# A change to a kernel

A Trainium2 kernel in Tile for eight cores. Each change is traced through the code before it is run; then its result is given, and at the end why.

## The inputs

From the reference program:

~~~python
D_MODEL = 1024
BATCH = 1
SEQ = 512
DEPTH = 1
GRID_W = 64
HEAD_DIM = 64
NA_HEADS = 8
NA_WIN_H = 8
NA_WIN_W = 16
GQA_HEADS = 8
GQA_KV_HEADS = 2
Q_BLOCK = 128
ROPE_THETA = 10000.0
PEER_HEADS = 8
PEER_NKEYS = 128
PEER_EXPERTS = PEER_NKEYS * PEER_NKEYS
PEER_QDIM = 256
PEER_HALF = PEER_QDIM // 2
PEER_TOPK = 16
PEER_CHUNK = 128
EPS = 1e-6
NA_WIDTH = NA_HEADS * HEAD_DIM
GQA_Q_WIDTH = GQA_HEADS * HEAD_DIM
GQA_KV_WIDTH = GQA_KV_HEADS * HEAD_DIM
IN_SPLITS = (NA_WIDTH, NA_WIDTH, NA_WIDTH, GQA_Q_WIDTH, GQA_KV_WIDTH, GQA_KV_WIDTH, D_MODEL, D_MODEL)
IN_WIDTH = sum(IN_SPLITS)
IN_SPLIT_POINTS = tuple(int(p) for p in np.cumsum(IN_SPLITS)[:-1])
kernel_name = "hybrid_natten_gqa_peer_encoder"
_drawn_inputs = setup_float32
def setup_float32(seed: int = 0) -> dict:
    key = jax.random.key(0)
    ks = jax.random.split(key, 16)
    f32 = jnp.float32
    nrm = lambda k, shape, scale: jax.random.normal(k, shape, f32) * scale
    return {
        "x": nrm(ks[0], (BATCH, SEQ, D_MODEL), 1.0),
        "norm1_g": 1.0 + nrm(ks[1], (DEPTH, D_MODEL), 0.1),
        "w_in": nrm(ks[2], (DEPTH, D_MODEL, IN_WIDTH), D_MODEL ** -0.5),
        "na_rpb": nrm(ks[3], (DEPTH, NA_HEADS, 2 * NA_WIN_H - 1, 2 * NA_WIN_W - 1), 0.5),
        "gqa_q_norm_g": 1.0 + nrm(ks[4], (DEPTH, HEAD_DIM), 0.1),
        "gqa_k_norm_g": 1.0 + nrm(ks[5], (DEPTH, HEAD_DIM), 0.1),
        "w_proj_a": nrm(ks[6], (DEPTH, NA_WIDTH, D_MODEL), NA_WIDTH ** -0.5),
        "w_proj_b": nrm(ks[7], (DEPTH, GQA_Q_WIDTH, D_MODEL), GQA_Q_WIDTH ** -0.5),
        "w_out": nrm(ks[8], (DEPTH, D_MODEL, D_MODEL), D_MODEL ** -0.5),
        "norm2_g": 1.0 + nrm(ks[9], (DEPTH, D_MODEL), 0.1),
        "peer_w_q": nrm(ks[10], (DEPTH, D_MODEL, PEER_HEADS * PEER_QDIM), D_MODEL ** -0.5),
        "peer_sub_keys": nrm(ks[11], (DEPTH, PEER_HEADS, 2, PEER_NKEYS, PEER_HALF), PEER_HALF ** -0.5),
        "peer_u": nrm(ks[12], (DEPTH, PEER_EXPERTS, D_MODEL), D_MODEL ** -0.5),
        "peer_v": nrm(ks[13], (DEPTH, PEER_EXPERTS, D_MODEL), PEER_HEADS ** -0.5),
        "norm_f_g": 1.0 + nrm(ks[14], (D_MODEL,), 0.1),
    }
def setup_float32(seed=0):
    import zlib
    import numpy as np
    out = dict(_drawn_inputs(seed))
    spreads = {}
    factors = {'gqa_q_norm_g': 4.656, 'gqa_k_norm_g': 4.395}
    for name, (base, spread) in spreads.items():
        noise = np.random.default_rng([zlib.crc32(name.encode()), seed]).standard_normal(out[name].shape)
        drawn = base * np.exp(spread * noise) if base else spread * noise
        out[name] = jnp.asarray(drawn.astype(out[name].dtype))
    for name, factor in factors.items():
        out[name] = (out[name] * factor).astype(out[name].dtype)
    return out
def setup_inputs():
    return {k: jnp.asarray(v).astype(jnp.bfloat16) for k, v in setup_float32(0).items()}
~~~

## The kernel

This version passes the check below. Parts that the changes do not touch are left out, as marked.

~~~python
import numpy as np
import ml_dtypes
from concourse import mybir
import concourse.bass as bass
from concourse.kernels.custom_comms.mesh import tile_mesh_alltoall_device, tile_mesh_allgather_device
BF = mybir.dt.bfloat16
F32 = mybir.dt.float32
U32 = mybir.dt.uint32
I32 = mybir.dt.int32
SYNC = mybir.DependencyInfo(mybir.DependencyClass.Sync, mybir.DependencyReason.DATA)
ALL = [list(range(8))]
A8 = ("core_a", "core_b", "hbm")
ACT = mybir.ActivationFunctionType
OP = mybir.AluOpType
AX = mybir.AxisListType
NEG = -1e30
EPS = 1e-6
def input_shard_spec():
    return {
        "na_rpb": (None, A8, None, None),
        "peer_w_q": (None, None, A8),
        "peer_sub_keys": (None, A8, None, None, None),
    }
def _tables():
    bf = ml_dtypes.bfloat16
    inv = 10000.0 ** (-np.arange(16, dtype=np.float32) / 16)
    t = np.arange(512)
    ang = np.stack([(t // 64)[:, None] * inv, (t % 64)[:, None] * inv], 1).astype(np.float32)
    cos, sin = np.cos(ang), np.sin(ang)
    c = np.stack([cos, cos], 2).reshape(512, 64)
    s = np.stack([-sin, sin], 2).reshape(512, 64)
    rope = np.stack([c, s], 1).reshape(4, 128, 2, 64).transpose(1, 2, 0, 3)
    q = np.arange(64)
    st = np.clip(q - 8, 0, 48)
    win = (q[None, :] >= st[:, None]) & (q[None, :] < st[:, None] + 16)
    msk = np.where(win, 0.0, NEG).astype(np.float32)
    msk = np.concatenate([msk[::-1], msk[::-1]], 0)
    xch = np.kron(np.eye(2, dtype=np.float32), np.eye(64, dtype=np.float32)[::-1])
    iota = np.broadcast_to(np.arange(128, dtype=np.float32), (128, 128))
    cb = np.concatenate([np.eye(128, dtype=np.float32), np.ones((128, 128), np.float32), iota, msk, xch, np.tile(np.eye(16, dtype=np.float32), (8, 1)), np.tile(np.eye(4, dtype=np.float32), (32, 1))], 1)
    return np.ascontiguousarray(rope, dtype=np.float32), cb.astype(bf)
def kernel(tc, ins, outs):
    nc = tc.nc
    V, S, T, P = nc.vector, nc.scalar, nc.tensor, nc.gpsimd
    rope_np, cb_np = _tables()
    rope_d = nc.inline_tensor(rope_np, name="ropetab")
    cb_d = nc.inline_tensor(cb_np, name="cbtab")
    pid = nc.sync.partition_id()
    kvo = (pid // 4) * 64
    with (
        tc.sbuf_pool(name="sb", bufs=1) as sb,
        tc.psum_pool(name="ps", bufs=1) as ps,
        tc.tile_pool(name="dr", bufs=1, space=bass.MemoryType.DRAM) as dr,
        tc.manual_schedule(),
    ):
        esz = {BF: 2, F32: 4, U32: 4, I32: 4}
        MX = {}
        cur = {"k": 0, "a": 0, "w": 0, "q": 0, "u": 0}
        K0 = 16384
        base = {"k": 0, "t": K0, "u": K0 + 32768, "q": K0 + 65536, "w": K0 + 98304, "a": K0 + 131072}
        def mk(name, shape, dt, reg, at=None):
            n = int(np.prod(shape[1:])) * esz[dt]
            n = (n + 31) // 32 * 32
            if at is None:
                at = cur[reg]
                cur[reg] += n
            MX[reg] = max(MX.get(reg, (0, '')), (at + n, name))
            return sb.tile(shape, dt, name=name, tag=name, offset=base[reg] + at)
        def mt(name):
            return ps.tile([128, 1024], BF, name=name, tag="mm", bufs=6)
        def tp(name):
            return ps.tile([128, 1024], BF, name=name, tag="tp", bufs=2)
        def mm(name):
            return ps.tile([128, 512], F32, name=name, tag="mm", bufs=6)
        def bcast(ap, shape):
            return ap.to_broadcast(shape)
        cb = mk("cb", [128, 596], BF, "k")
        ident, ones, iota, wmask, xchg = cb[:, 0:128], cb[:, 128:256], cb[:, 256:384], cb[:, 384:448], cb[:, 448:576]
        seld = (cb[:, 576:592], cb[:, 592:596])
        gro = mk("gro", [24, 128], BF, "k")
        gcol = mk("gcol", [128, 24], F32, "k")
        g1f, g2f, gff = gcol[:, 0:8], gcol[:, 8:16], gcol[:, 16:24]
        iou = mk("iou", [128, 128], U32, "k")
        code = mk("code", [128, 80], U32, "k")
        keys = mk("keys", [128, 2, 128], BF, "k")
        KT = mk("KT", [128, 2, 128], BF, "k")
        x1T = mk("x1T", [128, 8, 64], F32, "k")
        xownT = mk("xownT", [128, 8, 64], BF, "k")
        xown = mk("xown", [64, 1024], BF, "k")
        x = mk("x", [128, 4, 1024], BF, "a")
        xT = mk("xT", [128, 8, 512], BF, "a")
        wr = mk("wr", [128, 8, 640], BF, "a")
        whi = mk("whi", [128, 8, 128], BF, "a")
        xgT = mk("xgT", [128, 8, 512], BF, "a")
        wlo = mk("wlo", [128, 8, 128], BF, "a")
        ropet = mk("ropet", [128, 2, 4, 64], F32, "a")
        gqk = mk("gqk", [128, 2, 64], BF, "a")
        ropeC = mk("ropeC", [128, 4, 2, 64], F32, "a")
        ropeS = mk("ropeS", [128, 4, 2, 64], F32, "a")
        T2 = mk("T2", [128, 14, 64], BF, "a")
        zrow = mk("zrow", [128, 128], BF, "a")
        wab = mk("wab", [128, 8, 1024], BF, "w")
        wout = mk("wout", [128, 8, 1024], BF, "w")
        un = [mk(f"un{i}", [128, 4, 1024], BF, "u") for i in range(4)]
        uT = sb.tile([128, 8, 2048], BF, name="uT", tag="uT", offset=base["t"])
        wq = mk("wq", [128, 8, 256], BF, "q")
        epst = mk("epst", [128, 1], F32, "k")
        zd = dr.tile([15, 128], BF, name="zd")
        xin = ins["x"][0].rearrange("(a p) d -> p a d", p=128)
        w_in = ins["w_in"][0].rearrange("(n p) c -> p n c", p=128)
        def expert_rows(name, i):
            return ins[name][0, bass.ds(pid * 2048 + i * 512, 512), :].rearrange("(i p) d -> p i d", p=128)
        D = nc.sync.dma_start
        def wload(lo, n, off):
            D(out=wr[:, :, lo:lo + n], in_=w_in[:, :, bass.ds(off, n)])
        gains = [ins["norm1_g"][0], ins["norm2_g"][0], ins["norm_f_g"]]
        def gload(j):
            D(out=gro[j * 8:j * 8 + 8, :], in_=gains[j].rearrange("(n p) -> n p", p=128))
        D(out=x[:, 0, :], in_=xin[:, 0, :])
        D(out=cb[:], in_=cb_d[:, :])
        D(out=x[:, 1, :], in_=xin[:, 1, :])
        for j in range(3):
            gload(j)
        for a in range(2, 4):
            D(out=x[:, a, :], in_=xin[:, a, :])
        wload(128, 64, pid * 64 + 1536)
        wload(192, 64, kvo + 2048)
        D(out=ropet[:], in_=rope_d[:, :, :, :])
        for j, g in enumerate(("gqa_q_norm_g", "gqa_k_norm_g")):
            D(out=gqk[:, j, :], in_=ins[g][0:1, :].to_broadcast([128, 64]))
        P.memset(zrow[0:15, :], NEG)
        D(out=zrow[0:15, 48:79], in_=ins["na_rpb"][0, 0])
        wload(0, 64, pid * 64)
        wload(64, 64, pid * 64 + 512)
        D(out=zd[:, :], in_=zrow[0:15, :])
        wload(256, 64, kvo + 2176)
        wload(320, 64, pid * 64 + 1024)
        for rr in range(2):
            z0 = zd[1 - rr:15 - rr, :]
            D(out=T2[64 * rr:64 * rr + 64, :, :], in_=bass.AP(z0.tensor, z0.offset, [[1, 64], [128, 14], [1, 64]]))
        wload(384, 256, pid * 256 + 2304)
        wo_in = ins["w_out"][0].rearrange("(n p) d -> p n d", p=128)
        D(out=wab[0:64], in_=ins["w_proj_a"][0].rearrange("(r p) d -> p r d", p=64))
        D(out=wab[64:128], in_=ins["w_proj_b"][0].rearrange("(r p) d -> p r d", p=64))
        D(out=xown[:], in_=ins["x"][0, bass.ds(pid * 64, 64), :])
        D(out=keys[:], in_=ins["peer_sub_keys"][0, 0].rearrange("p n c -> n p c"))
        for j in range(2):
            D(out=wout[:, :, j * 512:(j + 1) * 512], in_=wo_in[:, :, j * 512:(j + 1) * 512])
        D(out=wq[:], in_=ins["peer_w_q"][0].rearrange("(n p) c -> p n c", p=128))
        LNEXP = "natural_log_exp_and_others"
        def rsqrt(out, in_, scale=1.0):
            S.activation(out, in_, ACT.Ln, bias=epst[:], scale=scale)
            S.activation(out, out, ACT.Exp, scale=-0.5)
        junk = mk("junk", [128, 512], BF, "k")
        V.memset(junk[:], 0.0)
        jn = [0]
        def warm(n):
            jn[0] += 1
            z = mm(f"warm{jn[0]}")
            for _ in range(n):
                T.matmul(z[:], lhsT=junk[:, 0:128], rhs=junk[:], start=True, stop=True)
        P.memset(epst[:], EPS)
        S.preload_act_table_set(LNEXP)
        P.iota(iou[:], [[1, 128]], base=0, channel_multiplier=0)
        P.iota(code[:, 0:64], [[16, 8], [1, 8]], base=0, channel_multiplier=0)
        P.iota(code[:, 64:72], [[1, 8]], base=8, channel_multiplier=0)
        P.iota(code[:, 72:80], [[16, 8]], base=128, channel_multiplier=0)
        ssq = mk("ssq", [128, 4], F32, "k")
        sqj = mk("sqj", [128, 1024], BF, "t", at=0)
        rstd = mk("rstd", [128, 4], F32, "k")
        vv = mk("vv", [128, 8], F32, "k")
        vt_ = mk("vt_", [128, 8], F32, "k")
        Rb = mk("Rb", [128, 512], F32, "a")
        warm(6)
        def x_t(a, t):
            for n in range(8):
                T.transpose(t[:, n * 128:(n + 1) * 128], x[:, a, n * 128:(n + 1) * 128], ident)
            V.tensor_copy(xT[:, :, a * 128:(a + 1) * 128], t[:].rearrange("p (n t) -> p n t", n=8))
        def ssum(a):
            S.activation(sqj[:], x[:, a, :], ACT.Square, accum_out=ssq[:, a:a + 1])
        def w_split(n):
            if n % 3 == 2:
                P.tensor_scalar(whi[:, n, :], wr[:, n, 128:256], g1f[:, n:n + 1], None, OP.mult)
            else:
                S.activation(whi[:, n, :], wr[:, n, 128:256], ACT.Copy, scale=g1f[:, n:n + 1])
            V.scalar_tensor_tensor(wlo[:, n, :], wr[:, n, 128:256], g1f[:, n:n + 1], whi[:, n, :], OP.mult, OP.subtract)
        def xgs(n):
            V.tensor_scalar(xgT[:, n, :], xT[:, n, :], g1f[:, n:n + 1], None, OP.mult)
        x_t(0, tp("xt0"))
        x_t(1, tp("xt1"))
        gtp = mt("gtp")
        T.transpose(gtp[:, 0:24], gro[:], ident[0:24, 0:24])
        V.tensor_copy(gcol[:], gtp[:, 0:24])
        x_t(2, mt("xt2"))
        x_t(3, mt("xt3"))
        for a in range(4):
            ssum(a)
        warm(4)
        for n in range(8):
            w_split(n)
        CS = [128, 4, 64]
        for j in range(2):
            P.tensor_tensor(ropeC[:, :, j, :], ropet[:, 0], gqk[:, j, :].unsqueeze(1).to_broadcast(CS), OP.mult)
        for h in range(2):
            for j in range(2):
                P.tensor_tensor(
                    ropeS[:, :, j, :].rearrange("p a (s h i) -> p a s h i", s=2, h=2)[:, :, :, h, :],
                    ropet[:, 1].rearrange("p a (s h i) -> p a s h i", s=2, h=2)[:, :, :, h, :],
                    gqk[:, j, :].rearrange("p (s h i) -> p s h i", s=2, h=2)[:, :, 1 - h, :].unsqueeze(1).to_broadcast([128, 4, 2, 16]), OP.mult)
        T2f = T2[:].rearrange("p x w -> p (x w)")
        Vt = mk("Vt", [128, 4, 128], BF, "a")
        qk32 = mk("qk32", [128, 4, 2, 64], F32, "a")
        sq32 = mk("sq32", [128, 8, 64], F32, "a", at=0)
        kn = mk("kn", [128, 4, 64], F32, "a", at=2048)
        t1 = mk("t1", [128, 4, 2, 64], F32, "a", at=4096)
        t2 = mk("t2", [128, 4, 2, 64], F32, "a", at=6144)
        ms = mk("ms", [128, 4, 2], F32, "k")
        xn = mk("xn", [128, 8, 512], BF, "t", at=2048)
        rq = mk("rq", [128, 4], F32, "k")
        r2 = mk("r2", [128, 4], F32, "k")
        qkaT = mk("qkaT", [128, 2, 512], BF, "a")
        qaT, kaT = qkaT[64:128, 0, :], qkaT[64:128, 1, :]
        sendY = mk("sendY", [128, 8, 64], BF, "a")
        sendG = mk("sendG", [128, 8, 128], BF, "a")
        X1 = mk("X1", [128, 4, 2, 64], BF, "a")
        X2 = mk("X2", [128, 4, 2, 64], BF, "a")
        X3 = mk("X3", [128, 4, 64], BF, "a")
        nat = [mm(f"nat{a}") for a in range(4)]
        def nat_mm(a, n):
            for w, st, sp in ((whi, n == 0, False), (wlo, False, n == 7)):
                T.matmul(nat[a][:, 0:128], lhsT=xT[:, n, a * 128:(a + 1) * 128], rhs=w[:, n, :], start=st, stop=sp)
        for n in range(8):
            for a in range(3):
                nat_mm(a, n)
        for n in range(8):
            nat_mm(3, n)
        def nat_out(a):
            S.copy(qk32[:, a].rearrange("p j d -> p (j d)"), nat[a][:, 0:128])
        def nat_sq(h):
            S.activation(sq32[:, 4 * h:4 * h + 4], qk32[:, 2 * h:2 * h + 2].rearrange("p a j d -> p (a j) d"), ACT.Square)
        def rope_c(h):
            a2 = slice(2 * h, 2 * h + 2)
            V.tensor_tensor(t1[:, a2], qk32[:, a2], ropeC[:, a2], OP.mult)
        def rope_s(eng, h, k):
            a2 = slice(2 * h, 2 * h + 2)
            v = [z[:, a2].rearrange("p a j (s h i) -> p (a j s) h i", s=2, h=2) for z in (t2, qk32, ropeS)]
            eng.tensor_tensor(v[0][:, :, k, :], v[1][:, :, 1 - k, :], v[2][:, :, k, :], OP.mult)
        def rope_add(h):
            a2 = slice(2 * h, 2 * h + 2)
            V.tensor_tensor(t1[:, a2], t1[:, a2], t2[:, a2], OP.add)
        def ms_sum(h):
            V.tensor_reduce(ms[:, 2 * h:2 * h + 2, :].rearrange("p a j -> p (a j)"), sq32[:, 4 * h:4 * h + 4], AX.X, OP.add)
        rsqrt(rstd[:], ssq[:], 1.0 / 1024)
        for n in range(5, 8):
            S.activation(xgT[:, n, :], xT[:, n, :], ACT.Copy, scale=g1f[:, n:n + 1])
        for a in range(3):
            nat_out(a)
        nat_sq(0)
        nat_out(3)
        nat_sq(1)
        for n in range(5):
            xgs(n)
        rsb = mk("rsb", [128, 2, 4], BF, "k")
        V.tensor_copy(rsb[:, 0], rstd[:])
        V.tensor_tensor(rsb[:, 1], rstd[:], rsb[:, 0], OP.subtract)
        rbp = mm("rbp")
        for a in range(4):
            for h in range(2):
                T.matmul(rbp[:, a * 128:(a + 1) * 128], lhsT=rsb[:, h, a:a + 1].to_broadcast([128, 128]), rhs=ident, start=(h == 0), stop=(h == 1))
        V.scalar_tensor_tensor(r2[:], rstd[:], 1.0 / 64, rstd[:], OP.mult, OP.mult)
        rope_c(0)
        ms_sum(0)
        rope_s(P, 0, 0)
        rope_s(P, 0, 1)
        rope_add(0)
        rope_s(P, 1, 0)
        P.tensor_tensor(T2[:], T2[:], wmask.unsqueeze(1).to_broadcast([128, 14, 64]), OP.add)
        rope_c(1)
        ms_sum(1)
        rope_s(V, 1, 1)
        V.tensor_tensor(ms[:], ms[:], r2[:].unsqueeze(2).to_broadcast([128, 4, 2]), OP.mult)
        rsqrt(ms[:], ms[:])
        rope_add(1)
        V.tensor_tensor(ms[:], ms[:], rstd[:].unsqueeze(2).to_broadcast([128, 4, 2]), OP.mult)
        S.copy(Rb[:], rbp[:])
        S.copy(X1[:, :, 0, :], t1[:, :, 0, :])
        V.tensor_tensor(kn[:], t1[:, :, 1, :], ms[:, :, 1:2].to_broadcast([128, 4, 64]), OP.mult)
        V.tensor_copy(X2[:, :, 0, :], kn[:])
        P.tensor_tensor(X1[:, :, 1, :], t1[:, :, 0, :], X1[:, :, 0, :], OP.subtract)
        V.tensor_copy(X2[:, :, 1, :], X2[:, :, 0, :])
        V.tensor_tensor(X3[:], kn[:], X2[:, :, 0, :], OP.subtract)
        for n in range(8):
            P.tensor_tensor(xn[:, n, :], xgT[:, n, :], Rb[:], OP.mult)
        V.tensor_scalar(rq[:], ms[:, :, 0], 0.125, None, OP.mult)
        pq = mm("pqk")
        for n in range(8):
            T.matmul(pq[:], lhsT=wr[:, n, 0:128], rhs=xgT[:, n, :], start=(n == 0), stop=(n == 7))
        vps = {}
        def v_proj(h, lo=0, hi=16):
            if lo == 0:
                vps[h] = ps.tile([128, 512], F32, name=f"vps{h}", tag="tp", bufs=2)
            z = vps[h]
            for an in range(lo, hi):
                    a, n = 2 * h + an // 8, an % 8
                    T.matmul(z[:, (a % 2) * 128:(a % 2 + 1) * 128], lhsT=xgT[:, n, a * 128:(a + 1) * 128], rhs=wr[:, n, 256:384], start=(n == 0), stop=(n == 7))
        def v_out(h):
            for a in (2 * h, 2 * h + 1):
                S.activation(Vt[:, a, :], vps[h][:, (a % 2) * 128:(a % 2 + 1) * 128], ACT.Copy, scale=rstd[:, a:a + 1])
        X1T = mk("X1T", [128, 512], BF, "a")
        X2T = mk("X2T", [128, 512], BF, "a")
        X3T = mk("X3T", [64, 512], BF, "a")
        Pm = [mk(f"Pm{i}", [128, 4, 512], BF, "q", at=8192 + i * 4096) for i in range(2)]
        PT = [mk(f"PT{i}", [128, 4, 4, 128], BF, "a", at=8192 + i * 4096) for i in range(2)]
        nmx = mk("nmx", [128, 2, 4], F32, "k")
        sm = mk("sm", [128, 4, 2], F32, "k")
        yn = mk("yn", [128, 4, 128], BF, "a", at=26624)
        spt = {}
        def scores(j, ats=(0, 1)):
            js = slice(j * 128, (j + 1) * 128)
            for at in ats:
                spt[at, j] = mm(f"s{at}{j}")
            if 0 in ats:
                T.matmul(spt[0, j][:], lhsT=qaT[:, js], rhs=kaT, start=True, stop=False)
            if 1 in ats:
                T.matmul(spt[1, j][:], lhsT=X1T[0:64, js], rhs=X3T[:], start=True, stop=False)
                T.matmul(spt[1, j][:], lhsT=X1T[:, js], rhs=X2T[:], start=False, stop=True)
            if 0 in ats:
                T.matmul(spt[0, j][:], lhsT=xchg, rhs=T2f[:, (6 - 2 * j) * 64:(14 - 2 * j) * 64], start=False, stop=True)
        def smax(at, j):
            V.tensor_reduce(nmx[:, at, j:j + 1], spt[at, j][:], AX.X, OP.max, negate=True)
            if at == 1:
                V.tensor_tensor(nmx[:, 1, j:j + 1], nmx[:, 1, j:j + 1], rq[:, j:j + 1], OP.mult)
        def sexp(at, j):
            S.activation(Pm[at][:, j, :], spt[at, j][:], ACT.Exp, bias=nmx[:, at, j:j + 1], scale=rq[:, j:j + 1] if at else 1.0, accum_out=sm[:, j, at:at + 1])
        def ptr(at, j0, nj, ev):
            t = mt(f"pt{at}{j0}")
            for j in range(nj):
                for k in range(4):
                    T.transpose(t[:, (j * 4 + k) * 128:(j * 4 + k + 1) * 128], Pm[at][:, j0 + j, k * 128:(k + 1) * 128], ident)
            ev(PT[at][:, j0:j0 + nj].rearrange("p j k q -> p (j k q)"), t[:, 0:nj * 512])
        def av(at, py, js):
            for j in js:
                for k in range(4):
                    T.matmul(py[:, j * 64:j * 64 + 64], lhsT=PT[at][:, j, k, :], rhs=Vt[:, k, 64 - at * 64:128 - at * 64], start=(k == 0), stop=(k == 3))
        def norm_y(at, py):
            V.tensor_tensor(yn[:, :, at * 64:at * 64 + 64], py[:, 0:256].rearrange("p (j d) -> p j d", d=64),
                            sm[:, :, at:at + 1].to_broadcast([128, 4, 64]), OP.mult)
        uev = [0]
        def u_tile(i, eng, pool=tp):
            t = pool(f"ut{i}")
            for n in range(8):
                T.transpose(t[:, n * 128:(n + 1) * 128], un[i // 4][:, i % 4, n * 128:(n + 1) * 128], ident)
            (S.copy if eng else V.tensor_copy)(uT[:, :, i * 128:(i + 1) * 128], t[:].rearrange("p (n e) -> p n e", n=8))
        def gate_mm(gi, pg, lo=0, hi=8):
            for n in range(lo, hi):
                last = T.matmul(pg[:], lhsT=wr[:, n, 384 + gi * 128:512 + gi * 128], rhs=xn[:, n, :], start=(n == 0), stop=(n == 7))
            return last
        def gate_tanh(gi, pg):
            return S.activation(sendG[:, :, gi * 64:64 + gi * 64], pg[:].rearrange("p (s t) -> p s t", s=8), ACT.Tanh, scale=0.5)
        v_proj(0)
        v_proj(1, 0, 4)
        tx2 = mt("tx2")
        tx3 = mt("tx3")
        tx1 = mt("tx1")
        for a in range(4):
            T.transpose(tx1[:, a * 128:(a + 1) * 128], X1[:, a].rearrange("p j d -> p (j d)"), ident)
        for a in range(4):
            T.transpose(tx2[:, a * 128:(a + 1) * 128], X2[:, a].rearrange("p j d -> p (j d)"), ident)
        for a in range(4):
            T.transpose(tx3[0:64, a * 128:(a + 1) * 128], X3[:, a], ident)
        v_proj(1, 4, 16)
        V.scalar_tensor_tensor(qaT, pq[0:64, :], 0.125, Rb[0:64, :], OP.mult, OP.mult)
        V.tensor_copy(X1T[:], tx1[:, 0:512])
        S.copy(X2T[:], tx2[:, 0:512])
        V.tensor_copy(X3T[:], tx3[0:64, 0:512])
        V.tensor_tensor(kaT, pq[64:128, :], Rb[64:128, :], OP.mult)
        v_out(0)
        v_out(1)
        scores(0, (1,))
        scores(1, (1,))
        smax(1, 0)
        sexp(1, 0)
        smax(1, 1)
        sexp(1, 1)
        scores(0, (0,))
        scores(1, (0,))
        smax(0, 0)
        sexp(0, 0)
        scores(2)
        smax(0, 1)
        sexp(0, 1)
        smax(1, 2)
        sexp(1, 2)
        scores(3)
        smax(0, 2)
        sexp(0, 2)
        smax(1, 3)
        sexp(1, 3)
        smax(0, 3)
        sexp(0, 3)
        S.preload_act_table(ACT.Tanh)
        ptr(1, 0, 2, V.tensor_copy)
        ptr(0, 0, 2, V.tensor_copy)
        pg0 = mm("pg0")
        gate_mm(0, pg0, 0, 1)
        ptr(1, 2, 2, V.tensor_copy)
        gate_mm(0, pg0, 1, 3)
        ptr(0, 2, 2, V.tensor_copy)
        V.reciprocal(sm[:], sm[:])
        py1 = mm("py1")
        py0 = mm("py0")
        gate_mm(0, pg0, 3, 4)
        av(0, py0, (0, 1))
        av(1, py1, range(4))
        norm_y(1, py1)
        av(0, py0, (2, 3))
        norm_y(0, py0)
        gate_mm(0, pg0, 4, 8)
        pg1 = mm("pg1")
        t = tp("yt")
        for j in range(4):
            T.transpose(t[:, j * 128:(j + 1) * 128], yn[:, j, :], ident)
        V.tensor_copy(sendY[:], t[:, 0:512].rearrange("p (s t) -> p s t", s=8))
        gating = gate_mm(1, pg1, 0, 2)
        gate_mm(1, pg1, 2, 8)
        gate_tanh(0, pg0)
        gated = gate_tanh(1, pg1)
        recvY = mk("recvY", [128, 8, 64], BF, "a", at=4096)
        recvG = mk("recvG", [128, 8, 128], BF, "a", at=5120)
        with tc.collective(replica_groups=ALL, shared_outs=[recvY[:], recvG[:]], sems=2) as cc:
            incs = [cc.remote_dma_broadcast_einops(o[:], i[:], remote_sem=q, rearrange="R P S F -> S P R F")
                    for o, i, q in ((recvY, sendY, cc.sems[0]), (recvG, sendG, cc.sems[1]))]
            for o, q, n in zip((recvY, recvG), cc.sems, incs):
                cc.wait_inc(q, n, acquire=[o[:]])
        for i, sl, after in ((0, slice(0, 2), gating), (0, slice(2, 4), gated), (1, slice(0, 4), None), (2, slice(0, 2), None)):
            l1 = D(out=un[i][:, sl], in_=expert_rows("peer_u", i)[:, sl])
            if after is not None:
                tc.add_manual_dep(l1.ins, after.ins.name, SYNC, reason="load order")
        S.preload_act_table_set(LNEXP)
        cur["a"] = 40960
        m1 = mk("m1", [128, 2, 256], F32, "a")
        m2 = mk("m2", [128, 2, 256], F32, "a")
        mT = mk("mT", [128, 8, 64], BF, "a")
        for h in range(2):
            pa, pb = mm(f"pa{h}"), mm(f"pb{h}")
            hs = slice(4 * h, 4 * h + 4)
            for n in range(4):
                for r in range(8):
                    for pz, lo in ((pa, 0), (pb, 64)):
                        T.matmul(pz[:, n * 64:(n + 1) * 64], lhsT=wab[lo:lo + 64, r, (4 * h + n) * 128:(4 * h + n + 1) * 128], rhs=recvY[lo:lo + 64, r, :], start=(r == 0), stop=(r == 7))
            V.scalar_tensor_tensor(m1[:, h].rearrange("p (r t) -> p r t", r=2), recvG[:, 2 * h:2 * h + 2, :], 1.0, pa[:, 0:256].rearrange("p (r t) -> p r t", r=2), OP.add, OP.mult)
            V.scalar_tensor_tensor(m2[:, h].rearrange("p (r t) -> p r t", r=2), recvG[:, 4 + 2 * h:6 + 2 * h, :], 1.0, pb[:, 0:256].rearrange("p (r t) -> p r t", r=2), OP.add, OP.mult)
            V.tensor_tensor(mT[:, hs].rearrange("p r t -> p (r t)"), m1[:, h], m2[:, h], OP.add)
        t = mt("xo")
        for n in range(8):
            T.transpose(t[:, n * 64:(n + 1) * 64], xown[:, n * 128:(n + 1) * 128], ident[0:64, 0:64])
        S.copy(xownT[:].rearrange("p n t -> p (n t)"), t[:, 0:512])
        t = mt("kt")
        for k in range(2):
            T.transpose(t[:, k * 128:(k + 1) * 128], keys[:, k, :], ident)
        S.copy(KT[:].rearrange("p k n -> p (k n)"), t[:, 0:256])
        sqb = mk("sqb", [128, 8, 64], BF, "a")
        x1g = mk("x1g", [128, 8, 64], F32, "a")
        pss = mm("pss")
        pxs = [mm(f"px{h}") for h in range(2)]
        def px_mm(h, k0):
            for n in range(4):
                for k in range(k0, k0 + 4):
                    T.matmul(pxs[h][:, n * 64:(n + 1) * 64], lhsT=wout[:, k, (4 * h + n) * 128:(4 * h + n + 1) * 128], rhs=mT[:, k, :], start=(n == 0 and k == 0), stop=(n == 3 and k == 7))
        u_tile(0, 1, mt)
        px_mm(0, 0)
        px_mm(1, 0)
        u_tile(1, 1, mt)
        for h in range(2):
            hs = slice(4 * h, 4 * h + 4)
# ... lines 476 to 491 left out
        for i in range(2, 6):
            u_tile(i, (i + 1) % 2, mt)
        xg = mk("xg", [128, 8, 8, 64], BF, "a", at=0)
        xgh = [xg[:, :, 4 * h:4 * h + 4, :].rearrange("p r n t -> p r (n t)") for h in range(2)]
# ... lines 496 to 500 left out
        tc.add_manual_dep(l2.ins, normed.ins.name, SYNC, reason="load order")
        D(out=un[3][:], in_=expert_rows("peer_u", 3))
        for i in range(6, 10):
            u_tile(i, (i + 1) % 2, mt)
        NG = 20
        DC = [(20, 12), (32, 16), (48, 16)]
        NT = (12, 32)
# ... lines 508 to 514 left out
        qT = mk("qT", [128, 2, 4, 128], BF, "a")
        pqq = [mm(f"pq{p}") for p in range(2)]
        for h in range(2):
            for p in range(2):
# ... lines 519 to 526 left out
        def own_rows(b):
            for h in range(2):
                pxb = mm(f"pxb{b}{h}")
                for n in range(4):
                    T.matmul(pxb[:, n * 128:(n + 1) * 128], lhsT=x1rep[b][:, 4 * h + n, :], rhs=ident, start=True, stop=True)
                S.copy(xnb[b][:, h * 512:(h + 1) * 512], pxb[:])
        own_rows(0)
        act = mk("act", [128, 16, 352], BF, "a", at=8192)
        def rt(name, shape, dt):
            return mk(name, shape, dt, "a")
# ... lines 537 to 557 left out
        def key_scores(ch):
            psc = pscs[ch] = mm(f"psc{ch}")
            for m in range(2):
                for p in range(2):
                    g = m * 2 + p
                    T.matmul(psc[:, g * 128:(g + 1) * 128], lhsT=qT[:, p, 2 * ch + m], rhs=KT[:, p, :], start=True, stop=True)
        def top_keys(ch):
            d = rtt[ch]
            sc, tmp, v = d["sc"], d["tmp"], d["v16"]
            scf = sc[:].bitcast(F32)
            V.scalar_tensor_tensor(sc[:], pscs[ch][:].bitcast(U32).rearrange("p (g n) -> p g n", g=4), 0xFFFFFF80,
                                   iou[:].unsqueeze(1).to_broadcast([128, 4, 128]), OP.bitwise_and, OP.bitwise_or)
            for g in range(4):
                V.max(v[:, g, 0:8], scf[:, g, :])
            for g in range(4):
                V.match_replace(tmp[:, g, :], v[:, g, 0:8], scf[:, g, :], -3e38)
            for g in range(4):
                V.max(v[:, g, 8:16], tmp[:, g, :])
# ... lines 576 to 599 left out
        def pairs_tanh(ch):
            d = rtt[ch]
            S.activation(d["th"][:], d["dif"][:], ACT.Tanh, scale=0.5)
        def decode(ch):
            d = rtt[ch]
# ... lines 605 to 620 left out
        def idx_out(ch):
            d = rtt[ch]
            t = tp(f"ix{ch}")
            ms_ = (1,) if ch == 0 else (0, 1)
            for q in range(3):
# ... lines 626 to 639 left out
        GB = [(0, 16), (16, 4)]
# ... lines 641 to 644 left out
        def split_rows():
            V.tensor_copy(jg[:].rearrange("p h (q k) -> p q h k", q=3), rtt[0]["ijg"][0:32, 1].rearrange("p q (h k) -> p q h k", h=4))
        def send_idx0():
            d = rtt[0]
            with tc.collective(replica_groups=ALL, shared_outs=[xq[0][:], xq[1][:], d["idx"][:]], sems=3) as cc:
                incs = [cc.remote_dma_broadcast_einops(xq[0][:], d["ijg"][:, 0].rearrange("p q k -> p (q k)"), remote_sem=cc.sems[0], rearrange="R (a S t) f -> S (R a t) f", sizes=dict(a=4, t=4)),
                        cc.remote_dma_broadcast_einops(xq[1][:], jg[:], remote_sem=cc.sems[1], rearrange="R (S t) h f -> S (R h t) f", sizes=dict(t=4)),
                        cc.remote_dma_broadcast_einops(d["idx"][:].rearrange("p q t -> p (q t)"), d["snd"][:].rearrange("p s q t -> p s (q t)"), remote_sem=cc.sems[2], rearrange="R k S f -> S (R k) f")]
                for o, q, n in zip((xq[0], xq[1], d["idx"]), cc.sems, incs):
                    cc.wait_inc(q, n, acquire=[o[:]])
        def gather_rows():
            for b, (lo, n) in enumerate(GB):
                z = V.scalar_tensor_tensor(gidx[:, lo:lo + n], xq[b][:, 0:n], 128.0, xq[b][:, n:2 * n], OP.mult, OP.add)
            return z
        def send_idx1():
            d = rtt[1]
            tile_mesh_alltoall_device(tc, d["idx"][:].rearrange("p q t -> p (q t)"), d["snd"][:].rearrange("p s q t -> p s (q t)"), "R k S f -> S (R k) f", replica_groups=ALL)
        def gather(dst, name, lo, hi):
            for k in range(lo, hi):
                P.indirect_dma_start(dst[k][:], None, ins[name][0], bass.IndirectOffsetOnAxis(ap=gidx[:, k:k + 1], axis=0))
        def dots(lo, hi, split=()):
            for k in range(lo, hi):
                xb = xnb[k // 16]
                if k in split:
                    V.tensor_tensor(ug[k][:], ug[k][:], xb[:], OP.mult)
                    S.activation(ug[k][:], ug[k][:], ACT.Copy, accum_out=actg[:, k:k + 1])
                else:
                    V.scalar_tensor_tensor(ug[k][:], ug[k][:], 1.0, xb[:], OP.mult, OP.mult, accum_out=actg[:, k:k + 1])
        def gathered_hidden():
            S.activation(actg[:], actg[:], ACT.Gelu)
            for b, (lo, n) in enumerate(GB):
                V.tensor_tensor(hg[:, lo:lo + n], actg[:, lo:lo + n], xq[b][:, 2 * n:3 * n], OP.mult)
                V.tensor_tensor(hsel[b][:], hg[:, lo:lo + n].unsqueeze(2).to_broadcast([128, n, n]), seld[b].unsqueeze(1).to_broadcast([128, n, n]), OP.mult)
        gs = [mk(f"gsend{c}", [128, 8, 16, n], BF, "q", at=c * 4096) for c, (_, n) in enumerate(DC)]
        gr = [mk(f"grecv{c}", [128, 8, 16, n], BF, "q", at=12288 + c * 4096) for c, (_, n) in enumerate(DC)]
        def sel(c, q):
            n = DC[c][1]
            off = 16 * (c == 2)
            return rtt[min(c, 1)]["idx"][:, q, off:off + n].unsqueeze(1).to_broadcast([128, 128, n])
        def onehot_a(c):
            return V.tensor_tensor(Aoh[c][:], iotaF[:, :, 0:DC[c][1]], sel(c, 0), OP.is_equal)
        def onehot_b(c):
            V.tensor_tensor(Boh[c][:], iotaF[:, :, 0:DC[c][1]], sel(c, 1), OP.is_equal)
            V.tensor_tensor(Boh[c][:], Boh[c][:], sel(c, 2), OP.mult)
        def build_mm(c):
            for b in range(DC[c][1] // 4):
                pg = mm(f"pG{c}{b}")
                for k in range(4):
                    tt = b * 4 + k
                    T.matmul(pg[:, k * 128:(k + 1) * 128], lhsT=Boh[c][:, :, tt], rhs=Aoh[c][:, :, tt], start=True, stop=True)
                S.copy(gs[c][:].rearrange("p s i t -> p (s i) t")[:, :, b * 4:(b + 1) * 4], pg[:].rearrange("p (t i) -> p i t", t=4))
        def send_g(ch):
            tile_mesh_alltoall_device(tc, gr[ch][:].rearrange("p r i t -> p r (i t)"), gs[ch][:].rearrange("p s i t -> p s (i t)"), replica_groups=ALL)
        def act_tiles(lo, hi):
            for i in range(lo, hi):
                pz = mm(f"pact{i}")
                for n in range(8):
                    T.matmul(pz[:, 0:352].rearrange("p (r t) -> p r t", r=8), lhsT=uT[:, n, i * 128:(i + 1) * 128], rhs=xg[:, :, n, NG:64], start=(n == 0), stop=(n == 7))
                S.activation(act[:, i, :], pz[:, 0:352], ACT.Gelu)
# ... lines 704 to 706 left out
        FT = [28, 36]
# ... lines 708 to 716 left out
        def gate_act(c, qs=range(4)):
            lo, n = DC[c]
            for q in qs:
                V.tensor_tensor(
                    hid[c][:, q * 4:q * 4 + 4, :].rearrange("p i (r t) -> p i r t", r=8),
                    act[:, q * 4:q * 4 + 4, :].rearrange("p i (r t) -> p i r t", r=8)[:, :, :, lo - NG:lo - NG + n],
                    gr[c][:, :, q * 4:q * 4 + 4, :].rearrange("p r i t -> p i r t"), OP.mult)
        def experts(c, lo, hi, ev, between={}):
            po = mm(f"po{c}{lo}")
            w = 8 * DC[c][1]
            for dd in range(lo, hi):
                if dd in between:
                    between[dd]()
                for i in range(16):
                    T.matmul(po[:, (dd - lo) * w:(dd - lo + 1) * w], lhsT=vt[i // 4][:, i % 4, dd * 128:(dd + 1) * 128], rhs=hid[c][:, i, :], start=(i == 0), stop=(i == 15))
            ev(osend[c][:, :, lo:hi, :], po[:, 0:(hi - lo) * w].rearrange("p (n s t) -> p s n t", n=hi - lo, s=8))
        pgo = {}
        def gathered_experts(lo, hi):
            if lo == 0:
                pgo[0] = mm("pgo")
            for k in range(lo, hi):
                b = k // 16
                c0, n = GB[b]
                for dd in range(8):
                    T.matmul(pgo[0][:, dd * NG + c0:dd * NG + c0 + n], lhsT=vg[k][:, dd * 128:(dd + 1) * 128], rhs=hsel[b][:, k - c0, :], start=(k == 0 and dd == 0), stop=(k == NG - 1 and dd == 7))
        def send_o(c):
            tile_mesh_alltoall_device(tc, orv[c][:], osend[c][:].rearrange("p s n t -> p s (n t)"), replica_groups=ALL)
        def fin_reduce(c):
            lo, n = DC[c]
            o = fin[c // 2]["x2"][:, :, lo - NG:lo - NG + n] if c < 2 else fin[1]["x2"][:, :, NG:NG + n]
            V.tensor_reduce(o, orv[c][:].rearrange("p r (n t) -> p n t r", n=8), AX.X, OP.add)
        def fin_x2(c, lo, hi, tok, src=None):
            x2 = fin[c]["x2"][:, :, lo:hi]
            V.tensor_tensor(x2, x2 if src is None else src, x1T[:, :, tok:tok + hi - lo], OP.add)
        def fin_sq(c):
            f = fin[c]
            S.activation(f["sq"][:], f["x2"][:], ACT.Square)
            V.tensor_tensor(f["x2g"][:], f["x2"][:], gff.unsqueeze(2).to_broadcast([128, 8, FT[c]]), OP.mult)
        def fin_norm():
            f = fin[0]
            n = FT[0]
            p2 = mm("pf0")
            for k in range(8):
                T.matmul(p2[:, 0:n], lhsT=ones, rhs=f["sq"][:, k, :], start=(k == 0), stop=(k == 7))
            rsqrt(f["rs"][:], p2[:, 0:n], 1.0 / 1024)
            V.tensor_tensor(f["yl"][:, :, 0:n], f["x2g"][:], f["rs"][:].unsqueeze(1).to_broadcast([128, 8, n]), OP.mult)
        def fin_out():
            f = fin[0]
            n = FT[0]
            t = tp("yt0")
            for k in range(8):
                q, nn = k // 2, k % 2
                T.transpose(t[q * 32:(q + 1) * 32, nn * 128:(nn + 1) * 128], f["yl"][:, k, :], ident, tile_position=(0, q * 32))
            V.tensor_copy(f["ys"][:], t[:, 0:256])
            tile_mesh_allgather_device(tc, yr[0][:], f["ys"][:], "R P F -> S P R F", replica_groups=ALL)
            ov = outs[0][0].rearrange("(r t) (q f) -> q t r f", r=8, q=4)
            for q in range(4):
                D(out=ov[q, NG:NG + n], in_=yr[0][q * 32:q * 32 + n])
        def fin_last():
            f = fin[1]
            n = FT[1]
            p2 = mm("pf1")
            for k in range(8):
                T.matmul(p2[0:n, 0:1], lhsT=f["sq"][:, k, :], rhs=ones[:, 0:1], start=(k == 0), stop=(k == 7))
            rs = f["rs"][0:n, 0:1]
            S.activation(rs, p2[0:n, 0:1], ACT.Ln, bias=epst[0:n], scale=1.0 / 1024)
            S.activation(rs, rs, ACT.Exp, scale=-0.5)
            ts = [tp(f"yt1{h}") for h in range(2)]
            for h in range(2):
                for k in range(4):
                    T.transpose(ts[h][0:n, k * 128:(k + 1) * 128], f["x2g"][:, 4 * h + k, :], ident)
            ys = [f["ys"][:, h * 512:(h + 1) * 512] for h in range(2)]
            V.tensor_scalar(ys[0], ts[0][0:n, 0:512], rs, None, OP.mult)
            S.activation(ys[1], ts[1][0:n, 0:512], ACT.Copy, scale=rs)
            with tc.collective(replica_groups=ALL, shared_outs=[z[:] for z in yr[1]], sems=2) as cc:
                incs = [cc.remote_dma_broadcast_einops(yr[1][h][:], ys[h], remote_sem=cc.sems[h], repeat="R P F -> S P R F") for h in range(2)]
# ... lines 793 to 798 left out
        SC = S.copy
# ... lines 800 to 824 left out
        for i in range(4):
            l3 = D(out=vt[i][:], in_=expert_rows("peer_v", i))
            if i == 3:
                tc.add_manual_dep(l3.ins, rows.ins.name, SYNC, reason="load order")
# ... lines 829 to 891 left out
~~~

## The check

Each version is built for the chip and then run in the instruction-level simulator with its race detector on. The run must end, and the outputs must be finite and agree with the reference within bounds. A version can fail by a data race, a semaphore race, a deadlock, NaN or inf, wrong values, a read of memory that it has not written, or a refusal by the build. The simulator fills memory that was never written with NaN and refuses most reads of bytes that still belong to an earlier tile. Tile gives a tile its slot at its first write; tiles of one tag take their slots in the order in which the code first writes them, while other ready work may be reordered; a deadlock over slots is found when the kernel is built.

## Change 1, to the kernel above

~~~diff
--- before.py
+++ after.py
@@ -115,17 +115,17 @@
             D(out=wr[:, :, lo:lo + n], in_=w_in[:, :, bass.ds(off, n)])
         gains = [ins["norm1_g"][0], ins["norm2_g"][0], ins["norm_f_g"]]
         def gload(j):
-            D(out=gro[j * 8:j * 8 + 8, :], in_=gains[j].rearrange("(n p) -> n p", p=128))
-        D(out=x[:, 0, :], in_=xin[:, 0, :])
-        D(out=cb[:], in_=cb_d[:, :])
-        D(out=x[:, 1, :], in_=xin[:, 1, :])
+            S.dma_start(out=gro[j * 8:j * 8 + 8, :], in_=gains[j].rearrange("(n p) -> n p", p=128))
+        for a in range(2):
+            S.dma_start(out=x[:, a, :], in_=xin[:, a, :])
         for j in range(3):
             gload(j)
-        for a in range(2, 4):
-            D(out=x[:, a, :], in_=xin[:, a, :])
+        D(out=cb[:], in_=cb_d[:, :])
         wload(128, 64, pid * 64 + 1536)
         wload(192, 64, kvo + 2048)
+        D(out=x[:, 2, :], in_=xin[:, 2, :])
         D(out=ropet[:], in_=rope_d[:, :, :, :])
+        D(out=x[:, 3, :], in_=xin[:, 3, :])
         for j, g in enumerate(("gqa_q_norm_g", "gqa_k_norm_g")):
             D(out=gqk[:, j, :], in_=ins[g][0:1, :].to_broadcast([128, 64]))
         P.memset(zrow[0:15, :], NEG)
@@ -191,13 +191,27 @@
         gtp = mt("gtp")
         T.transpose(gtp[:, 0:24], gro[:], ident[0:24, 0:24])
         V.tensor_copy(gcol[:], gtp[:, 0:24])
-        x_t(2, mt("xt2"))
-        x_t(3, mt("xt3"))
-        for a in range(4):
+        for a in range(2):
             ssum(a)
-        warm(4)
+        warm(3)
+        nat = [mm(f"nat{a}") for a in range(4)]
+        def nat_mm(a, n):
+            for w, st, sp in ((whi, n == 0, False), (wlo, False, n == 7)):
+                T.matmul(nat[a][:, 0:128], lhsT=xT[:, n, a * 128:(a + 1) * 128], rhs=w[:, n, :], start=st, stop=sp)
         for n in range(8):
             w_split(n)
+        for n in range(4):
+            for a in range(2):
+                nat_mm(a, n)
+        x_t(2, tp("xt2"))
+        for n in range(4, 8):
+            for a in range(2):
+                nat_mm(a, n)
+        x_t(3, tp("xt3"))
+        for a in range(2, 4):
+            for n in range(8):
+                nat_mm(a, n)
+        ssum(2)
         CS = [128, 4, 64]
         for j in range(2):
             P.tensor_tensor(ropeC[:, :, j, :], ropet[:, 0], gqk[:, j, :].unsqueeze(1).to_broadcast(CS), OP.mult)
@@ -210,10 +224,10 @@
         T2f = T2[:].rearrange("p x w -> p (x w)")
         Vt = mk("Vt", [128, 4, 128], BF, "a")
         qk32 = mk("qk32", [128, 4, 2, 64], F32, "a")
-        sq32 = mk("sq32", [128, 8, 64], F32, "a", at=0)
-        kn = mk("kn", [128, 4, 64], F32, "a", at=2048)
-        t1 = mk("t1", [128, 4, 2, 64], F32, "a", at=4096)
-        t2 = mk("t2", [128, 4, 2, 64], F32, "a", at=6144)
+        sq32 = mk("sq32", [128, 8, 64], F32, "t", at=12288)
+        kn = mk("kn", [128, 4, 64], F32, "t", at=14336)
+        t1 = mk("t1", [128, 4, 2, 64], F32, "t", at=16384)
+        t2 = mk("t2", [128, 4, 2, 64], F32, "t", at=18432)
         ms = mk("ms", [128, 4, 2], F32, "k")
         xn = mk("xn", [128, 8, 512], BF, "t", at=2048)
         rq = mk("rq", [128, 4], F32, "k")
@@ -225,15 +239,6 @@
         X1 = mk("X1", [128, 4, 2, 64], BF, "a")
         X2 = mk("X2", [128, 4, 2, 64], BF, "a")
         X3 = mk("X3", [128, 4, 64], BF, "a")
-        nat = [mm(f"nat{a}") for a in range(4)]
-        def nat_mm(a, n):
-            for w, st, sp in ((whi, n == 0, False), (wlo, False, n == 7)):
-                T.matmul(nat[a][:, 0:128], lhsT=xT[:, n, a * 128:(a + 1) * 128], rhs=w[:, n, :], start=st, stop=sp)
-        for n in range(8):
-            for a in range(3):
-                nat_mm(a, n)
-        for n in range(8):
-            nat_mm(3, n)
         def nat_out(a):
             S.copy(qk32[:, a].rearrange("p j d -> p (j d)"), nat[a][:, 0:128])
         def nat_sq(h):
@@ -250,15 +255,17 @@
             V.tensor_tensor(t1[:, a2], t1[:, a2], t2[:, a2], OP.add)
         def ms_sum(h):
             V.tensor_reduce(ms[:, 2 * h:2 * h + 2, :].rearrange("p a j -> p (a j)"), sq32[:, 4 * h:4 * h + 4], AX.X, OP.add)
+        nat_out(0)
+        nat_out(1)
+        nat_sq(0)
+        ssum(3)
         rsqrt(rstd[:], ssq[:], 1.0 / 1024)
-        for n in range(5, 8):
-            S.activation(xgT[:, n, :], xT[:, n, :], ACT.Copy, scale=g1f[:, n:n + 1])
-        for a in range(3):
-            nat_out(a)
-        nat_sq(0)
+        nat_out(2)
         nat_out(3)
         nat_sq(1)
-        for n in range(5):
+        rope_c(0)
+        ms_sum(0)
+        for n in range(8):
             xgs(n)
         rsb = mk("rsb", [128, 2, 4], BF, "k")
         V.tensor_copy(rsb[:, 0], rstd[:])
@@ -268,8 +275,6 @@
             for h in range(2):
                 T.matmul(rbp[:, a * 128:(a + 1) * 128], lhsT=rsb[:, h, a:a + 1].to_broadcast([128, 128]), rhs=ident, start=(h == 0), stop=(h == 1))
         V.scalar_tensor_tensor(r2[:], rstd[:], 1.0 / 64, rstd[:], OP.mult, OP.mult)
-        rope_c(0)
-        ms_sum(0)
         rope_s(P, 0, 0)
         rope_s(P, 0, 1)
         rope_add(0)
~~~

### Trace

1. The diff, in order.
- Loads: `gload` and x[:,0], x[:,1] go from `D` (sync) to `S.dma_start`. `cb` follows on sync. x[:,2] and x[:,3] are interleaved with `wload` and `ropet`.
- Front: `xt2`, `xt3` go from `mt` (tag mm) to `tp`. `warm(4)` becomes `warm(3)`. `nat` and `nat_mm` move up and interleave with the transposes. `ssum(2)` comes after them.
- Buffers: `sq32`, `kn`, `t1`, `t2` go from region "a" at 0..8192 to region "t" at 12288..20480.
- The old nat block is removed.
- Statistics: `ssum(3)` and `rsqrt` move among the `nat_out` calls. All eight `xgs` run on vector. `rope_c(0)` and `ms_sum(0)` come before them.

2. Loads. Can the scalar queue carry these copies? They are plain same-dtype HBM to SBUF copies, and the Trainium skill's DMA page gives such copies to SP or ACT. The sources are static, so the `pid` and `kvo` values, built on `nc.sync`, stay with sync. Bytes: x[:,0] and x[:,1] on scalar, x[:,2] and x[:,3] on sync, four disjoint 2048-byte ranges per partition. `gro` rows 0..8, 8..16 and 16..24 come from three loads. Order between queues is not needed, since no two loads share bytes. Readers (`T.transpose(... x[:, a ...] ..., ident)`, `gro[:]`) come after the loads in the code and get completion waits from the tracked dependencies. Every piece of x, `cb` and `gro` is still loaded once.

3. PSUM tag tp, two slots. First writes: xt0, xt1, xt2, xt3, vps0, vps1. xt2 needs xt0's release, which is the vector copy in `x_t(0, ...)`, issued early. xt3 needs xt1's. vps0 needs xt2's copy and vps1 needs xt3's. Could a copy wait on something behind it on tensor? Vector's queue runs copy xt0, copy xt1, `gcol`, eight `wlo`, copy xt2, copy xt3. The `wlo` writes need `whi` (scalar or gpsimd), `wr` and `gcol`. None waits on `nat_mm`. No cycle.

4. PSUM tag mm, six slots. First writes: warm1, gtp, warm2, nat0, nat1, nat2, nat3, rbp, pqk, then the tx tiles. Taken as slots: 0, 1, 2, 3, 4, 5, 0, 1, 2, then tx1, tx2, tx3 at 3, 4, 5. nat3 reuses warm1, which has no reader. rbp reuses gtp, freed by the `gcol` copy. The tx tiles need nat0, nat1 and nat2, freed by `nat_out(0..2)`. Afterwards s10 takes nat3's slot, s11 takes rbp's, freed by `S.copy(Rb...)`, and s00 takes a tx tile's, freed by its copy; s00 reads `qaT` and `kaT`, whose writes are printed before `scores`. Those two need only pq and `Rb`, so nothing loops back.

5. Accumulation. For a=0, n=0: whi with start=True, wlo with False. For n=3 both are False; then `x_t(2)` writes a tp bank, and n=4 resumes. n=7 ends on wlo with stop=True. Does the transpose clear nat0's or nat1's written bits? The Trainium skill's PSUM page limits the clear to the bank holding the output, and the two live tiles are in other banks. Each nat tile owns a bank, so nat0 and nat1 open together are independent. For a=2 and a=3 all eight n run consecutively, after xt2's and xt3's copies to xT. Every (a, n) pair still occurs once: 8+8+16 = 32.

6. Is any name used before it exists? `nat_mm` uses `whi`, `wlo`, `xT` and `nat`, all defined above it. `nat_out(0)` is after the definitions of `qk32`, `sq32`, `ropeC`, and `rope_c`, `ms_sum` are defined before their new calls. `rstd`, `ssq` exist earlier.

7. Scalar's queue: ssum 0, ssum 1, six whi pieces, ssum 2, nat_out 0 and 1, nat_sq(0), ssum 3, rsqrt, nat_out 2 and 3, nat_sq(1). Is `ssq` whole at `rsqrt(rstd[:], ssq[:], ...)`? Columns 0, 1, 2, 3 are written by ssums that all precede it, and the dependency is tracked. `nat_sq(0)` reads qk32 blocks 0 and 1, written just above; `nat_sq(1)` reads 2 and 3, also present.

8. Vector and gpsimd. `rope_c(0)` reads qk32[:, 0:2] and ropeC, the latter from gpsimd after its two whi pieces. `ms_sum(0)` reads sq32[:, 0:4]. Then xgs for n=0..7 covers all of `xgT`, replacing the removed scalar pieces 5..7; operands are SBUF bf16 with an fp32 per-partition scalar, legal on vector. Then rsb, r2 and so on. `rope_add(0)` waits for gpsimd's two `rope_s(P, 0, ...)`, which wait only for qk32 and ropeS. `rope_s(P, 1, 0)` waits for nat_out 2 and 3, whose scalar predecessors are ssums, nat copies and rsqrt. None needs vector beyond the xT copies already issued. No deadlock.

9. Region "t". Base K0, next region at K0+32768. sqj occupies 0..2048, xn 2048..10240, sq32 12288..14336, kn 14336..15360, t1 16384..18432, t2 18432..20480. These are disjoint. uT, 8·2048·2 = 32768 bytes, covers all of them and is first written by `u_tile(0, 1, mt)`, much later. Could that write overtake a rope reader? Those readers are traced earlier, so the tracked release of overlapped tiles orders the copy after them; the path through scores, attention and the first exchange separates them too. `mk` with `at` given never reads `cur["t"]`, so the missing key does no harm.

10. Region "a" at 0..8192 now holds x until recvY (4096..5120) and recvG (5120..7168), then xg at 0. Formerly t1 and t2 lay between. Can a peer's data land while x is still read? The last x readers are `x_t(3)` and `ssum(3)`. Both precede, by data, every local nat result and rstd. The collective names recvY and recvG as `shared_outs`, so their acquisition follows x's release before peers are told they may write. xn's place is unchanged, and PT at 8192 still overlays xT, whose readers are the nat matmuls and xgs.

11. Activation tables: Square, Copy, Ln and Exp under the preloaded LNEXP set, with Square and Copy used under it before as well. Arithmetic is unchanged except that three xgT pieces are rounded by vector instead of scalar, with one multiply each.

12. Weighing. No step gives a certain or a possible fault. The riskiest new access is recvY/recvG landing directly on x's bytes; `shared_outs` together with x's last reads in step 10 closes it. The next is the uT overlay of t1 and kn, closed by the tracked release. The forecast is a pass.

Verdict before the run: it passes the check (chance of passing: 88 in 100).

### Result

The version passed the check.

## Why change 1 passed

A near version deadlocked:

~~~text
concourse.bass_interp.DeadlockException: Deadlock detected!
Tile t2_334 (needed by I-377, InstTensorTensor from kernel.py::252) is waiting for a slot of tag 't2' (without tag= or offset=, a tile's tag is its name) of pool 'sb' (bufs=1); live tiles on the bytes of that tag's free slots: x_116.
Tile sq32_331 (needed by I-347, InstActivation from kernel.py::245) is waiting for a slot of tag 'sq32' (without tag= or offset=, a tile's tag is its name) of pool 'sb' (bufs=1); live tiles on the bytes of that tag's free slots: x_116.
[cut]
~~~

From that version to this one:

~~~diff
--- before.py
+++ after.py
@@ -225,8 +225,8 @@
         Vt = mk("Vt", [128, 4, 128], BF, "a")
         qk32 = mk("qk32", [128, 4, 2, 64], F32, "a")
-        sq32 = mk("sq32", [128, 8, 64], F32, "a", at=0)
-        kn = mk("kn", [128, 4, 64], F32, "a", at=2048)
-        t1 = mk("t1", [128, 4, 2, 64], F32, "a", at=4096)
-        t2 = mk("t2", [128, 4, 2, 64], F32, "a", at=6144)
+        sq32 = mk("sq32", [128, 8, 64], F32, "t", at=12288)
+        kn = mk("kn", [128, 4, 64], F32, "t", at=14336)
+        t1 = mk("t1", [128, 4, 2, 64], F32, "t", at=16384)
+        t2 = mk("t2", [128, 4, 2, 64], F32, "t", at=18432)
         ms = mk("ms", [128, 4, 2], F32, "k")
         xn = mk("xn", [128, 8, 512], BF, "t", at=2048)
~~~

The fragile place is the scalar order `nat_out(1)`, `nat_sq(0)`, `ssum(3)`. `ssum(3)` still reads `x[:, 3, :]`, and `x` (4·1024·2 = 8192 bytes at "a" 0..8192) is released only after its last reader.

In the near version `sq32` lay at "a" 0..2048, inside `x`. `nat_sq(0)` then needed `x` released, while the reader holding it stood behind `nat_sq(0)` on the same engine. The message says this for `sq32_331`, an `InstActivation` blocked by live tile `x_116`, and for `t2_334` at "a" 6144..8192. It does not name the reader, but the code does: `ssum(3)` is the only printed reader of `x` behind `nat_sq(0)`. `rope_c(0)` writing `t1` over `x` would wait too, but no printed line names it.

Here `sq32`, `kn`, `t1`, `t2` sit in "t" at 12288..20480, clear of `sqj` (0..2048) and `xn` (2048..10240), so none needs `x` released.

The old kernel had the "a" offsets safely because `for a in range(4): ssum(a)` preceded every `nat_sq`. The deciding rule comes from code and message: a first write waits for live tiles on its bytes, and under `tc.manual_schedule()` a later scalar read cannot pass it. The near version gives no program, so nothing reaches a chip.

The trace in hindsight. The forecast was right. Steps 7 and 9 came nearest: one lists `nat_sq(0)` before `ssum 3`, the other shows the new offsets disjoint. Neither asks what the old offsets would have done, so the deadlock risk is closed without being seen.

Step 8, "scalar predecessors are ssums, nat copies and rsqrt": `nat_sq(0)`, the blocked instruction of the near run, also precedes `nat_out(2)`. "None needs vector beyond the xT copies" is false: the nat results need vector's `wlo` and `gcol` writes.

Step 10, "Both precede, by data, every local nat result and rstd": `ssum(3)` feeds no nat result, only `ssq` and through it `rstd`; `x_t(3)` feeds, of the nat results, only nat3, and does not feed `rstd`.

The pass settles the doubts over tags mm and tp.

To carry over. When a late read of a large tile is moved behind first writes of scratch tiles on the same engine, check whether the scratch offsets overlay that large tile. If they do, then under `tc.manual_schedule()` the write waits for a release that needs the read behind it.
